# A change to a kernel

A Trainium2 kernel in Tile. Each change is traced through the code before it is run; then its result is given, and at the end why.

## The inputs

From the reference program:

~~~python
D_MODEL = 1024
BATCH = 1
SEQ = 256
DEPTH = 1
GRID_W = 64
CTX_LEN = 256
W_CONV = 1024
CONV_K = 31
W_LRU = 1024
LRU_HEADS = 8
LRU_HEAD_DIM = W_LRU // LRU_HEADS
LRU_CONV_K = 4
LRU_C = 8.0
N_GROUPS = 4
EXPERTS_PER_GROUP = 4
N_EXPERTS = N_GROUPS * EXPERTS_PER_GROUP
TOP_K_IN_GROUP = 2
D_EXPERT = 512
EPS = 1e-6
SPLITS = (W_CONV, 2 * W_CONV, 2 * W_CONV + W_LRU, 2 * W_CONV + 2 * W_LRU, 2 * W_CONV + 2 * W_LRU + D_MODEL)
REC0 = 2 * W_CONV + W_LRU
REC1 = 2 * W_CONV + 2 * W_LRU
IN_COLS = 2 * W_CONV + 2 * W_LRU + 2 * D_MODEL
kernel_name = "hybrid_conformer_rglru_hmoe_prefix_block"
~~~

The reference program's inputs, by name, type and shape:

~~~text
x: float32 [1, 256, 1024]
c: float32 [1, 1024]
ctx: float32 [1, 256, 1024]
c_ctx: float32 [1024]
w_ada: float32 [1, 1024, 6144]
b_ada: float32 [1, 6144]
g_mix: float32 [1, 1024]
w_in: float32 [1, 1024, 6144]
b_in: float32 [1, 6144]
conv_w: float32 [1, 31, 1024]
conv_b: float32 [1, 1024]
ln_g: float32 [1, 1024]
ln_b: float32 [1, 1024]
w_pa: float32 [1, 1024, 1024]
lru_conv_w: float32 [1, 4, 1024]
lru_conv_b: float32 [1, 1024]
w_r_f: float32 [1, 8, 128, 128]
b_r_f: float32 [1, 8, 128]
w_i_f: float32 [1, 8, 128, 128]
b_i_f: float32 [1, 8, 128]
lam_f: float32 [1, 1024]
w_r_b: float32 [1, 8, 128, 128]
b_r_b: float32 [1, 8, 128]
w_i_b: float32 [1, 8, 128, 128]
b_i_b: float32 [1, 8, 128]
lam_b: float32 [1, 1024]
w_pb: float32 [1, 1024, 1024]
w_o: float32 [1, 1024, 1024]
g_ffn: float32 [1, 1024]
w_grp: float32 [1, 1024, 4]
b_grp: float32 [1, 4]
w_er: float32 [1, 1024, 16]
b_er: float32 [1, 16]
w_gate: float32 [1, 16, 1024, 512]
w_up: float32 [1, 16, 1024, 512]
w_down: float32 [1, 16, 512, 1024]
g_final: float32 [1024]
~~~

## The kernel

This version passes the check below. Parts that the changes do not touch are left out, as marked.

~~~python
from contextlib import ExitStack
import concourse.bass as bass
import concourse.tile as tile
from concourse import mybir
from concourse._compat import with_exitstack
F32 = mybir.dt.float32
F32R = mybir.dt.float32r
BF = mybir.dt.bfloat16
I32 = mybir.dt.int32
AF = mybir.ActivationFunctionType
ALU = mybir.AluOpType
AX = mybir.AxisListType
PSUM = bass.MemoryType.PSUM
D = 1024
N = 256
NEXP = 16
FE = 512
EPS = 1e-6
XR0 = 3072
CAP = 64
STATIC = (8, 9, 10, 11)
NB = 15
NT = 8
# ... lines 24 to 38 stand in the diff
@with_exitstack
def hybrid_block(ctx: ExitStack, tc: tile.TileContext, a, out):
    nc = tc.nc
    in_order = [True]
    def io(ins):
        if in_order[0]:
            tc.keep_in_program_order(ins)
        return ins
    V, P, S, T = nc.vector, nc.gpsimd, nc.scalar, nc.tensor
    dma, dma2, dma3 = nc.sync.dma_start, nc.scalar.dma_start, nc.gpsimd.dma_start
    def keep_order(engines, since=0):
        for e in engines:
            before = None
            for ins in nc.cur_bb.bb.instructions[since:]:
                if ins.engine == e.engine:
                    if before is not None:
                        tc.add_manual_dep(ins, before, mybir.DependencyInfo(mybir.DependencyClass.NoSync,
                                                                            mybir.DependencyReason.DATA),
                                          reason="program order")
                    before = ins.name
    def pool(stack, name, side="left", **kw):
        return stack.enter_context(tc.tile_pool(name=name, bufs=1, side=side, **kw))
    cp = pool(ctx, "const")
    bp = pool(ctx, "big")
    wp = pool(ctx, "weights")
    front = ctx.enter_context(ExitStack())
    fp = pool(front, "front")
    ps = ctx.enter_context(tc.tile_pool(name="ps", bufs=1, space=PSUM))
    def big(shape, dt, name):
        return bp.tile(list(shape), dt, name=name, tag="b8", bufs=NB)
    def half(shape, dt=F32, name="t1"):
        return cp.tile(list(shape), dt, name=name, tag="t1", bufs=NS)
    def tmp(shape, dt=F32, name="t2"):
        return cp.tile(list(shape), dt, name=name, tag="t2", bufs=NT)
    def bank(tag, bufs, shape=(128, 512), dt=F32):
        return ps.tile(list(shape), dt, name=tag, tag=tag, bufs=bufs)
    def accum(i):
        return bank(("acca", "accb")[i % 2], 2)
    def misc(shape=(128, 512), dt=F32):
        return bank("misc", 2, shape, dt)
    def side_bank(shape=(128, 512)):
        return bank("side", 2, shape)
    def raw_tile(shape):
        return wp.tile(list(shape), F32, name="raw", tag="raw", bufs=NR)
    def bcast_rows(ap, n):
        return bass.AP(tensor=ap.tensor, offset=ap.offset, ap=[[0, 128], [1, n]])
# ... lines 85 to 89 left out
    io(dma(cc[:, :, 0], a["c"][0].rearrange("(p k) -> p k", k=8)))
    io(dma2(cc[:, :, 1], a["c_ctx"].rearrange("(p k) -> p k", k=8)))
    xin = big([128, 2, D], F32, "xin")
    xv = a["x"][0].rearrange("(b p) d -> p b d", p=128)
    io(dma(xin, xv))
    wada = a["w_ada"][0].rearrange("(p k) c -> p k c", k=8)
    jp = tmp([128, 128], I32, name="jp")
    io(P.iota(jp, pattern=[[1, 128]], base=0, channel_multiplier=-1))
    slots0 = cp.tile([128, 129], F32, name="slots0")
    io(P.iota(slots0, pattern=[[1, 129]], base=0, channel_multiplier=0,
           allow_small_or_imprecise_dtypes=True))
    slots = slots0[:, 1:129]
    ident = cp.tile([128, 128], F32, name="ident")
    io(V.tensor_scalar(ident, jp, 0.0, None, op0=ALU.is_equal))
    utri = cp.tile([128, 128], BF, name="utri")
    io(V.tensor_scalar(utri, jp, 0.0, None, op0=ALU.is_gt))
# ... lines 106 to 111 left out
    io(V.memset(inv, 1.0 / D))
# ... lines 113 to 121 left out
    io(S.activation(th, cc, AF.Tanh, scale=0.5))
    sc = fp.tile([128, 8, 32], F32, name="sc")
    io(V.memset(sc, 0.0))
    io(V.scalar_tensor_tensor(th, th, 1.0, cc, op0=ALU.add, op1=ALU.mult))
    io(V.tensor_scalar(sc[:, :, 0:2], th, 0.5, None, op0=ALU.mult))
    adas = tc.dram_tile([2, 4, 512], F32, name="adas")
    ada_w, ada_sum = {}, {}
    def ada_load(n):
        g, k = n // 8 + 1, n % 8
        ada_w[n] = raw_tile([128, 2048])
        dma(ada_w[n], wada[:, k, 2048 * g:2048 * g + 2048])
    def ada_step(n):
        g, k = n // 8, n % 8
        if k == 0:
            ada_sum[g] = misc()
        for j in range(4):
            T.matmul(ada_sum[g][32 * j:32 * j + 32, :], sc[:, k], ada_w[n][:, 512 * j:512 * j + 512],
                     start=(k == 0), stop=(k == 7))
    def ada_store(g):
        arow = tmp([128, 512], name="arow")
        S.activation(arow, ada_sum[g], AF.Copy)
        dma(adas[g], arow.rearrange("(j r) c -> j r c", r=32)[:, 0, :])
    win = a["w_in"][0]
    win_k = win.rearrange("(k p) c -> p k c", p=128)
    wsc, wraw = {}, {}
    rows = big([128, 2, D], F32, "rows")
    VI, NV, small_loads = {}, 0, []
    brows = tmp([12, 512], name="brows")
    rows3 = rows[0:3, 1]
# ... lines 151 to 157 stand in the diff
                     ("brf", a["b_r_f"].rearrange("l h d -> l (h d)")),
                     ("bif", a["b_i_f"].rearrange("l h d -> l (h d)")),
                     ("brb", a["b_r_b"].rearrange("l h d -> l (h d)")),
                     ("bib", a["b_i_b"].rearrange("l h d -> l (h d)"))):
        n = ap.shape[0]
        VI[name] = NV
        small_loads.append((rows[NV:NV + n, 0], ap))
        NV += n
    def some_small(n):
        for dst, src in small_loads[:n]:
            io(dma(dst, src))
        del small_loads[:n]
    def wload(src):
        raw = raw_tile((128, 4, 512))
        io(dma(raw, src))
        return raw
    for s4, c0 in enumerate((1024, 0, 1024, 0)):
        for i in range(2):
            wsc[s4, i] = big([128, 8, 256], F32, "wsc")
            io(dma(wsc[s4, i], wada[:, :, 1024 * i + 256 * s4:1024 * i + 256 * s4 + 256]))
            some_small(2 + 2 * (s4 > 0))
        wraw[c0, s4 // 2] = wload(win_k[:, 4 * (s4 // 2):4 * (s4 // 2) + 4, c0:c0 + 512])
        some_small(2)
    def wload(src):
        raw = raw_tile((128, 4, 512))
        io(dma(raw, src))
        return raw
    MAGIC = 0x5F3759DF
    def rsqrt(m, shape, alloc, e=V):
        y = alloc(shape, "rsy")
        t = alloc(shape, "rst")
        h = alloc(shape, "rsh")
        io(e.tensor_scalar(y.bitcast(I32), m.bitcast(I32), 1, None, op0=ALU.logical_shift_right))
        io(e.tensor_scalar(y.bitcast(I32), y.bitcast(I32), -1, MAGIC, op0=ALU.mult, op1=ALU.add))
        io(e.tensor_scalar(h, m, -0.5, None, op0=ALU.mult))
        n = shape[1]
        for _ in range(3):
            if n == 2:
                for b in range(n):
                    bs = slice(b, b + 1)
                    io(e.scalar_tensor_tensor(t[:, bs], y[:, bs], h[:, bs], y[:, bs], op0=ALU.mult, op1=ALU.mult))
                for b in range(n):
                    bs = slice(b, b + 1)
# ... lines 201 to 208 left out
        io(V.tensor_scalar(m, ssq, EPS, None, op0=ALU.add))
        return rsqrt(m, [128, 2], lambda s, n: cp.tile(s, F32, name=name + n))
    xnT = [big([128, 4, 512], F32, f"xnT{i}") for i in range(2)]
    def norm_scaled(si, src):
        xn = big([128, 2, D], F32, "xn")
        ssq = cp.tile([128, 2], F32, name=f"ssq{si}")
        for b in range(2):
            io(S.activation(xn[:, b], src[:, b], AF.Square, scale=1.0 / 32.0, accum_out=ssq[:, b:b + 1]))
        rs = row_rstd(ssq, f"rm{si}")
        for b in range(2):
            io(S.activation(xn[:, b], src[:, b], AF.Copy, scale=rs[:, b:b + 1]))
        return xn
    def norm_turned(si, xn):
        for b in range(2):
            for h in range(2):
                pt = bank("side" if si == 0 and b else "misc", 2, (128, 4, 128))
                for q in range(4):
                    t = 4 * h + q
                    io(T.transpose(pt[:, q, :], xn[:, b, 128 * t:128 * t + 128], ident))
                c0 = 256 * si + 128 * b
                io(V.tensor_copy(xnT[h][:, :, c0:c0 + 128], pt))
    xn_x = norm_scaled(1, xin)
    hxh, hxl = [], []
    for i in range(2):
        hxh.append(big([128, 4, 512], F32R, f"hxh{i}"))
        hxl.append(big([128, 4, 512], F32R, f"hxl{i}"))
    v3 = fp.tile([128, 8, 3], F32, name="v3")
    mod = fp.tile([128, 2, 2, 8], F32, name="mod")
    gsc = fp.tile([128, 2, 8], F32, name="gsc")
    def modulate(rr, c0, ts):
        hxs = {}
        for t in ts:
            hxs[t] = tmp([128, 256], name="hxt")
            io(V.tensor_scalar(hxs[t], xnT[t // 4][:, t % 4, c0:c0 + 256], gsc[:, rr, t:t + 1], mod[:, 0, rr, t:t + 1],
                               op0=ALU.mult, op1=ALU.add))
# ... lines 244 to 250 stand in the diff
            for k in range(8):
                r = 64 * (k % 2) + 32 * i
                io(T.matmul(pm[r:r + 32, :], sc[:, k], wsc[s4, i][:, k], start=(k < 2), stop=(k > 5)))
        arow = tmp([128, 256], name="arow")
        io(S.copy(arow, pm))
        return arow
    def modulation(s4, arow):
        pa = side_bank((128, 2, 2, 2))
        ts = slice(2 * s4, 2 * s4 + 2)
        for q in range(2):
            io(T.matmul(pa[:, q].rearrange("p i r -> p (i r)"), arow[:, 128 * q:128 * q + 128], rsel,
                        start=True, stop=True))
        io(V.tensor_tensor(mod[:, :, :, ts], pa.rearrange("p q i r -> p i r q"),
                        v3[:, ts, 1:3].rearrange("p q i -> p i q")[:, :, None].to_broadcast([128, 2, 2, 2]), op=ALU.add))
# ... lines 265 to 279 stand in the diff
    def mms(ops, start, stop, w=1):
        first, final = {}, {}
        n = [(i, pr) for i in range(len(ops)) for pr in ((0, 0), (0, 1) if w == 0 else (1, 0))] + \
            [(i, (1, 0) if w == 0 else (0, 1)) for i in range(len(ops))]
        for j, (i, pr) in enumerate(n):
            first.setdefault(id(ops[i][0]), j)
            final[id(ops[i][0])] = j
        for j, (i, pr) in enumerate(n):
            o, l, r = ops[i]
            ins = io(T.matmul(o, l[pr[0]], r[pr[1]], start=start and first[id(o)] == j,
                              stop=stop and final[id(o)] == j))
        return ins
    last = [None]
    def add_bias(o, i, stop=False):
        io(T.matmul(o, bsel[:, i:i + 1].to_broadcast([44, 128]), bhl, start=True, stop=stop))
    def project(act, w, c0, split=False):
        wv = w.rearrange("(k p) c -> p k c", p=128)
        o = [accum(0), accum(1)]
        for h in range(2):
            w = wsplit(wload(wv[:, 4 * h:4 * h + 4, c0:c0 + 512]))
            for bs in ((0,), (1,)) if split and h else ((0, 1),):
                for q in range(2):
                    last[0] = mms([(o[b], [x(4 * h + k, b) for x in act], w[k])
                                   for k in (2 * q, 2 * q + 1) for b in bs],
                                  start=(h + q == 0), stop=(h + q == 2))
        return o
    hx = [lambda kk, b, x=x: x[kk // 4][:, kk % 4, 256 + 128 * b:384 + 128 * b] for x in (hxh, hxl)]
    def cm(t):
        return lambda kk, b: t[:, kk, 128 * b:128 * b + 128]
    def to_cm(src, alt=False):
        pt = bank("side" if alt else "misc", 2, (128, 4, 128))
# ... lines 311 to 317 stand in the diff
        for b in range(2):
            io(S.activation(ts[b], og[c0][b], AF.Tanh, scale=0.5))
        return ts
    def glu_mul(ts, c0):
        for b in range(2):
# ... lines 323 to 341 stand in the diff
    def glu_product(c0, s4):
        mms([(og[c0][b], [x(2 * s4 + k, b) for x in hx], wglu[c0, s4][k]) for k in range(2) for b in range(2)],
            start=False, stop=(s4 == 3))
    wglu = {}
    cols = (1536, XR0, 512, XR0 + 512, 2048, 2560, 5120, 5632, 4096, 4608)
    wraws, wparts, outs = {}, {}, og
    def fetch(n):
        if n < 2 * len(cols):
            h, c0 = n % 2, cols[n // 2]
            wraws[n] = wload(win_k[:, 4 * h:4 * h + 4, c0:c0 + 512])
    def cast(n, q):
        if n < 2 * len(cols):
            wparts[n, q] = wsplit_half(wraws[n], q)
    def product(n, q):
        h, c0 = n % 2, cols[n // 2]
        turned_ = XR0 <= c0 < XR0 + D
        if h + q == 0:
            outs[c0] = [accum(t) for t in range(4 if turned_ else 2)]
            if not turned_:
                for b in range(2):
                    add_bias(outs[c0][b], c0 // 512)
        o, w = outs[c0], wparts[n, q]
        if turned_:
            last[0] = mms([(o[t], [x[:, 128 * t:128 * t + 128] for x in w[k]],
                            (hxh[h][:, 2 * q + k], hxl[h][:, 2 * q + k])) for k in range(2) for t in range(4)],
# ... lines 367 to 371 left out
    for _ in range(WARM0):
        T.matmul(warm[:, 0:128], ident, ident, start=True, stop=True)
    pms = modulation_sums(0)
    pv = side_bank((128, 8, 3))
    for t in range(8):
        io(T.transpose(pv[:, t], rows3[:, 128 * t:128 * t + 128], ident[0:3, 0:3]))
    io(V.tensor_copy(v3, pv))
    io(V.tensor_copy(bhl[0:12, :], brows))
    io(V.tensor_tensor(bhl[32:44, :], brows, bhl[0:12, :].bitcast(F32), op=ALU.subtract))
# ... lines 381 to 401 left out
    ct = big([128, 2, D], F32, "ct")
    dma(ct, a["ctx"][0].rearrange("(b p) d -> p b d", p=128))
    fetch(1)
    modulation(3, pms)
    pv = side_bank((128, 8, 64))
    for t in range(8):
        T.transpose(pv[:, t, 0:NV], rows[0:NV, 0, 128 * t:128 * t + 128], ident[0:NV, 0:NV])
    vt = fp.tile([128, 8, NV], F32, name="vt")
    S.activation(vt, pv[:, :, 0:NV], AF.Copy)
    def vec(name, t, off=0):
        i = VI[name] + off
        return vt[:, t, i:i + 1]
# ... lines 414 to 416 left out
    def constants():
# ... lines 418 to 420 left out
        yield
        V.scalar_tensor_tensor(ab, mx, 2.0, lam, op0=ALU.mult, op1=ALU.add)
        yield
        V.tensor_scalar(ab, ab, 87.0, None, op0=ALU.min)
        yield
        V.memset(sx, 1.0)
        yield
        V.memset(ng, 0.0)
        yield
        for j in range(6, -1, -1):
            st_ = float(2 ** j)
            V.tensor_scalar(gt, ab, st_ * LN2_HI, None, op0=ALU.is_ge)
            yield
            V.scalar_tensor_tensor(ab, gt, -st_ * LN2_HI, ab, op0=ALU.mult, op1=ALU.add)
            yield
            V.scalar_tensor_tensor(ng, gt, st_, ng, op0=ALU.mult, op1=ALU.add)
            yield
            V.tensor_scalar(gt, gt, 2.0 ** -st_ - 1.0, 1.0, op0=ALU.mult, op1=ALU.add)
            yield
            V.tensor_tensor(sx, sx, gt, op=ALU.mult)
            yield
        V.scalar_tensor_tensor(ab, ng, LN2_HI - LN2, ab, op0=ALU.mult, op1=ALU.add)
        yield
        V.tensor_scalar(ee, ab, -1.0 / 10, 1.0, op0=ALU.mult, op1=ALU.add)
        yield
        for j in range(9, 0, -1):
            V.tensor_tensor(ee, ee, ab, op=ALU.mult)
            yield
            V.tensor_scalar(ee, ee, -1.0 / j, 1.0, op0=ALU.mult, op1=ALU.add)
            yield
        V.tensor_tensor(ee, ee, sx, op=ALU.mult)
        yield
        V.tensor_scalar(zz, ee, 2.0, None, op0=ALU.add)
        yield
        V.reciprocal(zz, zz)
        yield
        V.tensor_tensor(zz, zz, ee, op=ALU.mult)
        yield
        V.tensor_tensor(z2, zz, zz, op=ALU.mult)
        yield
        V.tensor_scalar(pol, z2, 1.0 / 17.0, 1.0 / 15.0, op0=ALU.mult, op1=ALU.add)
        yield
        for cf in (13, 11, 9, 7, 5, 3, 1):
            V.tensor_tensor(pol, pol, z2, op=ALU.mult)
            yield
            V.tensor_scalar(pol, pol, 1.0 / cf, None, op0=ALU.add)
            yield
        V.tensor_tensor(pol, pol, zz, op=ALU.mult)
        yield
        V.scalar_tensor_tensor(pol, pol, 2.0, mx, op0=ALU.mult, op1=ALU.add)
        yield
        V.tensor_scalar(n8, pol, -8.0, None, op0=ALU.mult)
        yield
        V.tensor_scalar(p4, pol, 4.0, None, op0=ALU.mult)
        yield
        V.tensor_scalar(lnh, vt[:, :, VI["ln_g"]:VI["ln_g"] + 2], 0.5, None, op0=ALU.mult)
        yield
    consts = constants()
# ... lines 479 to 491 left out
    PAT = "b" * (sum(L0) + sum(L1)) + "r" * NR + "wwww" + "b" * L2
    groups = [("s", 0, 2), ("s", 2, 2)] + [("d", r, 4 if r == 8 else 2) for r in RANKS]
    chunks = []
    for g, (_, _, ne) in enumerate(groups):
        for key, kk in ((0, 8), (1, 8), (2, 4)):
            for h in range(2):
                for i in range(ne):
                    chunks.append((g, key, i, h, kk))
# ... lines 500 to 502 left out
    def chunk_tile(m):
        nxt[1] += 1
        kind = PAT[(nxt[1] - 1) % len(PAT)]
        if kind == "b":
            return big([128, m, 2048 // m], F32, "ew")
        tag, bufs = {"r": ("raw", NR), "w": ("ws", 4)}[kind]
        return wp.tile([128, m, 2048 // m], F32, name="ew", tag=tag, bufs=bufs)
    def load_chunk(p, key, i, h, kk, idx=None):
        m = kk // 2
        t = wt[p, key, i, h] = chunk_tile(m)
        if idx is None:
            src = wex[key][STATIC[groups[p][1] + i]].rearrange("(p k) c -> p k c", k=kk)
            return dma(t, src[:, m * h:m * h + m, :])
        return P.indirect_dma_start(out=t.rearrange("p k c -> p (k c)"), out_offset=None,
                                    in_=wex[key].rearrange("e (r k) c -> (e r) (k c)", k=m),
                                    in_offset=bass.IndirectOffsetOnAxis(ap=idx[:, i, h:h + 1], axis=0))
    def next_items():
# ... lines 520 to 522 left out
        for i in range(2):
# ... lines 524 to 532 left out
            for src, dst in ((posl, pd), (w16, wd)):
                V.tensor_tensor(q, src, sb, op=ALU.mult)
# ... lines 535 to 540 left out
    def load(n, event=None):
        for c in chunks[nxt[0]:nxt[0] + n]:
            kind, r, ne = groups[c[0]]
            ins = load_chunk(*c, idx=None if kind == "s" else idxd[:, r:r + ne])
# ... lines 545 to 547 left out
    yc = big([128, 8, 256], F32, "yc")
    yl = big([128, 8, 256], F32, "yl")
    gT = big([128, 8, 256], F32, "gT")
    wrec = [[a["w_r_f"][0], a["w_i_f"][0]], [a["w_r_b"][0], a["w_i_b"][0]]]
    gws, xrs, xcs, las, lts = {}, {}, {}, {}, {}
    def gate_weights(g):
        gws[g] = big([128, 2, 2, 4, 128], F32, "gw")
        for d in range(2):
            for m in range(2):
                dma(gws[g][:, d, m], wrec[d][m][4 * g:4 * g + 4].rearrange("h i j -> i h j"))
    def branch_in(g):
        o = outs[XR0 + 512 * g]
        xrs[g] = [tmp([128, 2, 256], name="xr") for _ in range(4)]
        for t in range(4):
            S.activation(xrs[g][t].rearrange("p s n -> p (s n)"), o[t], AF.Identity, bias=vec("bxr", 4 * g + t))
    def branch_conv(g):
        xc = xcs[g] = big([128, 4, 2, 256], F32, "xc")
        for t in range(4):
            ct_ = 4 * g + t
            xr = xrs[g][t]
            S.activation(xc[:, t], xr, AF.Identity, scale=vec("lcw", ct_, 2), bias=vec("lcb", ct_))
            for j, (o0, o1) in ((0, (2, 256)), (1, (1, 256)), (3, (0, 255))):
                xo = xc[:, t, :, o0:o1]
                V.scalar_tensor_tensor(xo, xr[:, :, o0 + j - 2:o1 + j - 2], vec("lcw", ct_, j), xo,
                                       op0=ALU.mult, op1=ALU.add)
    def gate_product(g, d, m, t, dst):
        o1 = side_bank()
        T.matmul(o1, gws[g][:, d, m, t], xcs[g][:, t].rearrange("p s n -> p (s n)"), start=True, stop=True)
        i = VI["brf"] + 2 * d + m
        S.activation(dst, o1, AF.Sigmoid, bias=vt[:, 4 * g + t, i:i + 1])
    def decay(g, d, ts):
        if 0 in ts:
            las[g, d] = big([128, 4, 512], F32, "la")
            lts[g, d] = big([128, 4, 512], F32, "lt")
        la, lt = las[g, d], lts[g, d]
        for t in ts:
            gate_product(g, d, 0, t, la[:, t])
            S.activation(lt[:, t], la[:, t], AF.Tanh, scale=p4[:, 4 * g + t, d:d + 1])
    def exps(g, d):
        for t in range(4):
            la = las[g, d][:, t]
            S.activation(la, la, AF.Exp, scale=n8[:, 4 * g + t, d:d + 1])
    def roots(g, d):
# ... lines 591 to 603 stand in the diff
            ct_ = 4 * g + t
            if d == 0:
                hh = tmp([128, 256])
                V.tensor_tensor_scan(hh, la[:, t, 0:256], lt[:, t, 0:256], 0.0, op0=ALU.mult, op1=ALU.add)
                V.tensor_tensor_scan(yl[:, ct_], la[:, t, 256:512], lt[:, t, 256:512], hh[:, 255:256],
                                     op0=ALU.mult, op1=ALU.add)
            else:
                hh = tmp([128, 512])
                V.tensor_tensor_scan(hh[:, 0:256][:, ::-1], la[:, t, 0:256][:, ::-1],
# ... lines 613 to 619 stand in the diff
        if part == 0:
            gel[h] = [tmp([128, 512]) for _ in range(2)]
        for b in range(2):
            q2 = gel[h][b]
            if part == 0:
                S.activation(q2, oy[b], AF.Square)
                P.tensor_scalar(q2, q2, 0.044715, 1.0, op0=ALU.mult, op1=ALU.add)
            if part == 1:
                V.tensor_tensor(q2, q2, oy[b], op=ALU.mult)
            if part == 2:
                S.activation(q2, q2, AF.Tanh, scale=0.7978845608028654)
            if part == 3:
                V.scalar_tensor_tensor(q2, q2, 1.0, oy[b], op0=ALU.add, op1=ALU.mult)
            if part == 4:
                S.activation(gT[:, 4 * h:4 * h + 4, 128 * b:128 * b + 128], to_cm(q2, b == 1), AF.Copy, scale=0.5)
    def gate_end(i, h):
        if i not in tg:
            tg[i] = big([128, 2, D], F32, f"tga{i}")
# ... lines 638 to 660 stand in the diff
            gates[1] = glu_tanh(1536)
        elif part == 1:
            glu_mul(gates[1], 512)
        else:
            glu(1, gates[1])
    parts = ((0, 1), (2, 3))
    actions = {
# ... lines 668 to 674 stand in the diff
    def do(n, i):
        for f, args in todo.get(4 * n + i, ()):
            f(*args)
    traced = len(nc.cur_bb.bb.instructions)
    for n in range(2 * len(cols)):
        fetch(n + 2)
        if n == 1:
# ... lines 682 to 707 stand in the diff
            wr = cp.tile([128, 8, 20], F32, name="wr")
            br20 = cp.tile([128, 20], F32, name="br20")
            for t, ap in ((wr[:, :, 0:4], a["w_grp"][0].rearrange("(k p) c -> p k c", p=128)),
                          (wr[:, :, 4:20], a["w_er"][0].rearrange("(k p) c -> p k c", p=128)),
                          (br20[:, 0:4], bcast_rows(a["b_grp"][0], 4)), (br20[:, 4:20], bcast_rows(a["b_er"][0], 16))):
                after(dma(t, ap), last[0])
        if 2 <= n < 18:
            if n < 17:
                ada_load(n - 1)
            ada_step(n - 2)
        if n in (10, 18):
            ada_store(n // 10 - 1 if n == 10 else 1)
    in_order[0] = False
# ... lines 721 to 728 stand in the diff
        P.tensor_tensor(prods[-1], gT[:, t:t + 2], yl[:, t:t + 2], op=ALU.mult)
    mh = big([128, 8, 256], F32R, "mh")
    ml = big([128, 8, 256], F32R, "ml")
    for t in range(0, 8, 2):
        S.activation(mh[:, t:t + 2], prods[t // 2], AF.Copy)
        P.tensor_tensor(ml[:, t:t + 2], prods[t // 2], mh[:, t:t + 2].bitcast(F32), op=ALU.subtract)
    xt = big([128, 2, D], F32, "xt")
    after(dma(xt, xv), last[0])
    ev_hx = last[0]
    load(sum(L0), ev_hx)
    load(L1[0], ev_hx)
    pmn = misc((128, 256))
    for t in range(8):
        T.matmul(pmn, inv, yc[:, t], start=(t == 0), stop=(t == 7))
    pvr = misc((128, 256))
    for t in range(8):
        V.tensor_tensor(yc[:, t], yc[:, t], pmn, op=ALU.subtract)
        q2 = tmp([128, 256])
        S.activation(q2, yc[:, t], AF.Square)
        T.matmul(pvr, inv, q2, start=(t == 0), stop=(t == 7))
    lm = tmp([128, 256], name="lm")
    V.tensor_scalar(lm, pvr, EPS, None, op0=ALU.add)
    ly = rsqrt(lm, [128, 256], lambda s, n: tmp(s, name=n))
    ah = big([128, 8, 256], F32R, "ah")
    al = big([128, 8, 256], F32R, "al")
    for t in range(8):
        V.tensor_tensor(yc[:, t], yc[:, t], ly, op=ALU.mult)
        w2 = tmp([128, 256])
        S.activation(w2, yc[:, t], AF.Identity, scale=lnh[:, t, 0:1], bias=lnh[:, t, 1:2])
        t2 = tmp([128, 256])
        S.activation(t2, w2, AF.Tanh)
# ... lines 760 to 766 stand in the diff
        ob = project((cm(mh), cm(ml)), a["w_pb"][0], 512 * h)
        load(L1[1 + h], last[0])
        for b in range(2):
            V.scalar_tensor_tensor(mg[:, b, hs], tg[1][:, b, hs], 1.0, ob[b], op0=ALU.add, op1=ALU.mult)
    ev_pb = last[0]
    adv = adas.rearrange("g j c -> (g j c)")
    rw1 = big([128, 2, D], F32, "rw1")
    gt1, sc2 = rw1[:, 0], rw1[:, 1]
    gt2 = cp.tile([128, D], F32, name="gt2")
    rows6, brow6, gain6 = (tmp([6, 512], name=n) for n in ("rows6", "brow6", "gain6"))
    V.memset(gain6, 1.0)
    after(dma(gain6[4:6], a["g_ffn"][0].rearrange("(h c) -> h c", c=512)), ev_pb)
    bada = a["b_ada"][0, 2048:6144]
    for i, r in enumerate((0, 3, 2)):
        for dst, src in ((brow6, bada), (rows6, adv)):
            after(dma(dst[2 * i:2 * i + 2], src[1024 * r:1024 * r + 1024].rearrange("(h c) -> h c", c=512)), ev_pb)
    one6 = cp.tile([6, 1], F32, name="one6")
    V.tensor_tensor(one6, ident[0:6, 4:5], ident[0:6, 5:6], op=ALU.add)
    V.tensor_tensor(rows6, rows6, brow6, op=ALU.add)
    V.scalar_tensor_tensor(rows6, rows6, one6, gain6, op0=ALU.add, op1=ALU.mult)
    S.activation(bhl[0:6, :], rows6, AF.Copy)
    V.tensor_tensor(bhl[32:38, :], rows6, bhl[0:6, :].bitcast(F32), op=ALU.subtract)
    for i, dst in enumerate((gt1, gt2, sc2)):
        for h in range(2):
            po = side_bank()
# ... lines 792 to 794 left out
    after(dma(gf8, a["g_final"].rearrange("(k c) -> k c", c=128)), ev_pb)
    sh8 = cp.tile([128, 8], F32, name="sh8")
    shb = cp.tile([128, 8], F32, name="shb")
    for dst, src in ((shb, bada), (sh8, adv)):
        after(dma(dst, src[1024:2048].rearrange("(p k) -> p k", k=8)), ev_pb)
    V.tensor_tensor(sh8, sh8, shb, op=ALU.add)
    shk = tmp([8, 128], name="shk")
    shkb = tmp([8, 128], name="shkb")
    for dst, src in ((shkb, bada), (shk, adv)):
        after(dma(dst, src[1024:2048].rearrange("(k p) -> k p", p=128)), ev_pb)
    V.tensor_tensor(shk, shk, shkb, op=ALU.add)
    psh = side_bank((128, 8))
    T.transpose(psh, shk, ident[0:8, 0:8])
    shT = cp.tile([128, 8], F32, name="shT")
    V.tensor_copy(shT, psh)
    psr = side_bank((128, 20))
    for k in range(8):
        T.matmul(psr, shT[:, k:k + 1].to_broadcast([128, 128]), wr[:, k], start=(k == 0), stop=(k == 7))
    V.tensor_tensor(br20, br20, psr, op=ALU.add)
    gh = big([128, 8, 256], F32R, "gh")
    gl = big([128, 8, 256], F32R, "gl")
    for h in range(2):
        hs = slice(512 * h, 512 * h + 512)
        oa = project((cm(ah), cm(al)), a["w_pa"][0], 512 * h)
        load(L1[3 + h], last[0])
        for b in range(2):
# ... lines 821 to 824 left out
            S.activation(t3, to_cm(mg[:, b, hs]), AF.Copy, scale=0.5)
            sl = (slice(None), slice(4 * h, 4 * h + 4), slice(128 * b, 128 * b + 128))
            S.activation(gh[sl], t3, AF.Copy)
            V.tensor_tensor(gl[sl], t3, gh[sl].bitcast(F32), op=ALU.subtract)
    ssq2 = cp.tile([128, 2, 2], F32, name="ssq2")
    xsh = big([128, 2, 8, 128], F32R, "xsh")
    xsl = big([128, 2, 8, 128], F32R, "xsl")
    lg20 = cp.tile([128, 2, 20], F32, name="lg20")
    def stay_warm(n):
        t = accum(1)
        for _ in range(n):
            tc.keep_in_program_order(T.matmul(t[:, 0:128], ident, ident, start=True, stop=True))
    plg = [None, None]
    for h in range(2):
        hs = slice(512 * h, 512 * h + 512)
        oo = project((cm(gh), cm(gl)), a["w_o"][0], 512 * h, split=True)
        for b in range(2):
# ... lines 842 to 848 left out
            S.activation(t2, xt[:, b, hs], AF.Square, scale=1.0 / 32.0, accum_out=ssq2[:, b, h:h + 1])
            if h == 0:
                plg[b] = side_bank((128, 20))
            else:
                stay_warm(WARM[b])
            for k in range(4 * h, 4 * h + 4):
                tc.keep_in_program_order(T.matmul(plg[b], xsT[:, k % 4], wr[:, k], start=(k == 0), stop=(k == 7)))
            xk = xs.rearrange("t (p k) -> t k p", k=8)
            ps_ = slice(64 * h, 64 * h + 64)
            S.activation(xsh[:, b, :, ps_], xk, AF.Copy)
            P.tensor_tensor(xsl[:, b, :, ps_], xk, xsh[:, b, :, ps_].bitcast(F32), op=ALU.subtract)
    front.close()
    ep = pool(ctx, "experts")
    eps.append(ep)
# ... lines 863 to 871 left out
    def small(shape, name, dt=F32):
        return rp.tile([128] + shape, dt, name=name)
    def onehot(dst, at, n):
        m = at.shape[2]
# ... lines 876 to 881 left out
    def gather(dst, sg, ns, kb, first=False):
        pr = side_bank((128, ns))
        for b in range(2):
            ins = T.matmul(pr, r2s[b].to_broadcast([128, 128]), sg[:, b].bitcast(F32), start=(b == 0), stop=(b == 1))
# ... lines 886 to 889 left out
        for k0 in range(0, 8, kb):
            pt = bank("accb", 2, (128, kb, ns)) if first and k0 // kb % 2 else misc((128, kb, ns))
            for k in range(k0, k0 + kb):
                i = 0
                for b in range(2):
                    for src in (xsh, xsl):
                        ins = T.matmul(pt[:, k - k0], src[:, b, k, :], sg[:, b], start=(i == 0), stop=(i == 3))
# ... lines 897 to 900 left out
            for k in range(k0, k0 + kb):
                S.activation(dst[:, k], dst[:, k], AF.Identity, bias=sh8[:, k:k + 1])
    def gathered(*parts, first=False):
        sg = tmp([128, 2, 256], F32R, name="sg")
        c = 0
        for at, n in parts:
            onehot(sg[:, :, c:c + n * at.shape[2]], at, n)
            c += n * at.shape[2]
        hg = big([128, 8, 256], F32, "hg")
        gather(hg, sg, 256, 2, first)
        return sg, hg
# ... lines 912 to 918 left out
    pin(V.tensor_tensor(rk, rk, eq, op=ALU.add))
    place = small([10, 4], "place")
    pin(V.tensor_reduce(place, rk, op=ALU.add, axis=AX.X))
# ... lines 922 to 930 left out
    pc = side_bank((128, 3, 16))
    stay_warm(WARM[2])
    tc.keep_in_program_order(T.matmul(pc[:, 0], utri, mk16[:, 0], start=True, stop=True))
    tc.keep_in_program_order(T.matmul(pc[:, 1], onesb, mk16[:, 0], start=True, stop=False))
    tc.keep_in_program_order(T.matmul(pc[:, 1], utri, mk16[:, 1], start=False, stop=True))
    tc.keep_in_program_order(T.matmul(pc[:, 2], onesb, mk16[:, 0], start=True, stop=False))
    tc.keep_in_program_order(T.matmul(pc[:, 2], onesb, mk16[:, 1], start=False, stop=True))
# ... lines 938 to 943 left out
    V.tensor_reduce(gmx, gl4, op=ALU.max, axis=AX.X)
    gd = small([2, 4], "gd")
    V.tensor_tensor(gd, gl4, gmx[:, :, None].to_broadcast([128, 2, 4]), op=ALU.subtract)
    S.activation(gd, gd, AF.Tanh, scale=-0.5)
    V.tensor_scalar(gd, gd, 1.0, None, op0=ALU.add)
    V.reciprocal(gd, gd)
    pg = small([2], "pg")
    V.tensor_reduce(pg, gd, op=ALU.add, axis=AX.X)
    V.tensor_scalar(pg, pg, 2.0, -4.0, op0=ALU.mult, op1=ALU.add)
    V.reciprocal(pg, pg)
    V.tensor_scalar(pg, pg, 0.25, None, op0=ALU.mult)
# ... lines 955 to 959 left out
    V.tensor_reduce(dd, es, op=ALU.add, axis=AX.X)
    S.activation(dd, dd, AF.Tanh, scale=-0.5)
    V.tensor_tensor(sgn, sgn, dd[:, :, :, None].to_broadcast(e44), op=ALU.mult)
    V.tensor_tensor(sgn, two[:, :, 1:5], sgn, op=ALU.subtract)
# ... lines 964 to 968 left out
    P.iota(iota16, pattern=[[1, 16]], base=-16, channel_multiplier=0, allow_small_or_imprecise_dtypes=True)
    row0 = ep.tile([128, 2], F32, name="row0")
    P.iota(row0, pattern=[[1, 2]], base=4096, channel_multiplier=2, allow_small_or_imprecise_dtypes=True)
# ... lines 972 to 981 left out
    V.tensor_reduce(rank, gr, op=ALU.add, axis=AX.X)
# ... lines 983 to 994 left out
    for src, dsts in ((pos, ((posd[:, :, 0:2], 0), (posd[:, :, 4:14], 2))), (w16, ((wd12, 0),))):
        V.tensor_tensor(sq, selb, src[:, :, None].to_broadcast([128, 2, 12, 16]), op=ALU.mult)
        for dst, r in dsts:
            V.tensor_reduce(dst, sq[:, :, r:r + dst.shape[2]], op=ALU.add, axis=AX.X)
    V.tensor_scalar(posd[:, :, 2:4], posd[:, :, 0:2], -float(CAP), None, op0=ALU.add)
    done = small([16], "done")
    V.tensor_scalar(done, rank, 2.0, float(CAP), op0=ALU.is_lt, op1=ALU.mult)
    V.tensor_scalar(done, done, float(CAP), None, op0=ALU.add)
    few = small([16], "few")
    for r, d in ((8.0, -float(CAP // 2)), (12.0, float(CAP // 2))):
        V.tensor_scalar(few, rank, r, d, op0=ALU.is_ge, op1=ALU.mult)
        V.tensor_tensor(done, done, few, op=ALU.add)
    rem = ep.tile([128, 16], F32, name="rem")
    V.tensor_tensor(rem, pc[:, 2], done, op=ALU.subtract)
    posl = ep.tile([128, 2, 16], F32, name="posl")
    V.tensor_tensor(posl, pos, done[:, None].to_broadcast([128, 2, 16]), op=ALU.subtract)
# ... lines 1011 to 1019 left out
    gfin = pool(ctx, "late").tile([128, D], F32, name="gfin")
    def count(i):
        return nc.values_load(cint[0:1, i:i + 1], min_val=0, max_val=N)
    def to_slots(st, sg):
        pst = misc((128, 2, 128))
        for b in range(2):
            T.transpose(pst[:, b, :], sg[:, b].bitcast(F32), ident)
        V.tensor_copy(st, pst)
    def swiglu(t1, ac, g, u, n):
        S.activation(t1[:n], g, AF.Tanh, scale=0.5)
# ... lines 1030 to 1032 left out
    def scatter(od, st, ws, sums):
        yvs = [tmp([128, 512], name="yv") for _ in range(2)] if sums else [None, None]
        for c in range(2):
# ... lines 1036 to 1039 left out
            if not sums:
                yh, yl = (tmp([128, 512], F32R, name=n) for n in ("yh", "yl"))
                S.activation(yh, yv, AF.Copy)
                V.tensor_tensor(yl, yv, yh.bitcast(F32), op=ALU.subtract)
                add(c, [(st, yh), (st, yl)])
# ... lines 1045 to 1049 left out
    def add(c, ops):
        cs = slice(512 * c, 512 * c + 512)
        for b in range(2):
            po = side_bank()
            for i, (s_, y) in enumerate(ops):
                T.matmul(po, s_[:, b, :], y, start=(i == 0), stop=(i == len(ops) - 1))
            V.tensor_tensor(xt[:, b, cs], xt[:, b, cs], po, op=ALU.add)
    ssq3 = cp.tile([128, 2, 2], F32, name="ssq3")
    def square(b, h):
        t2 = tmp([128, 512])
        S.activation(t2, xt[:, b, 512 * h:512 * h + 512], AF.Square, scale=1.0 / 32.0, accum_out=ssq3[:, b, h:h + 1])
    def up(p, ne, key, sls):
        o = [accum(j) for j in range(len(sls))]
        n = 128 // ne
        for k in range(8):
            for j, sl in enumerate(sls):
                for i in range(ne):
                    T.matmul(o[j][n * i:n * i + n, :], sl(i, k), wt[p, key, i, k // 4][:, k % 4, :],
# ... lines 1068 to 1071 left out
    def down(p, ne, at, final=True):
        od = [accum(1), accum(1)]
        n = 128 // ne
        for h in range(2):
            for c in range(2):
                for k in (2 * h, 2 * h + 1):
                    for i in range(ne):
                        T.matmul(od[c][n * i:n * i + n, :], at[:, k, n * i:n * i + n],
# ... lines 1080 to 1083 left out
    def turned(ac, n):
        pt = misc((128, 4, 128))
        for q in range(4):
            T.transpose(pt[:, q, :n], ac[:n, q, :], ident[:n, :n])
        return pt[:, :, :n]
    def slot_weights(sg, w):
        ne = w.shape[2]
        n = 128 // ne
        ws = eps[0].tile([128, 1], F32, name="ws", tag="ws", bufs=3)
        pw = side_bank((128, ne))
        for b in range(2):
            T.matmul(pw, sg[:, b].bitcast(F32), w[:, b], start=(b == 0), stop=(b == 1))
# ... lines 1096 to 1098 left out
    def run(p, ne, sls):
        acs = []
        for og, ou in zip(up(p, ne, 0, sls), up(p, ne, 1, sls)):
            t1, ac = tmp([128, 512], name="t1"), tmp([128, 4, 128], name="ac")
            swiglu(t1, ac, og, ou, 128)
            acs.append(ac)
        return acs
    def finish(p, ne, ac, sg, ws, final=True, sums=False):
        at = tmp([128, 4, 128], name="at")
        S.activation(at, turned(ac, 128), AF.Copy)
        st = half([128, 2, 128], F32R, name="st")
        to_slots(st, sg)
# ... lines 1111 to 1113 left out
    def extra_pair():
        pd, wd, idx = next_items()
        sg, hg = gathered((pd, C2))
        s2 = tmp([128, 2, 2, CAP], F32R, name="s2")
        V.tensor_copy(s2, sg.rearrange("t b (i s) -> t b i s", i=2)[:, :, :, 0:CAP].bitcast(F32))
# ... lines 1119 to 1124 left out
    def group(p, parts):
        kind, r, ne = groups[p]
        w = (wst if kind == "s" else wd12)[:, :, r:r + ne]
        acs = run(p, ne, [columns(hg, c, 128 // ne, 128 // ne) for _, hg, c in parts])
        def rest():
            for j, (sg, _, c) in enumerate(parts):
                sl = sg[:, :, c:c + 128]
                finish(p, ne, acs[j], sl, slot_weights(sl, w), j == len(parts) - 1,
                       p + 1 == len(groups) and j == len(parts) - 1)
# ... lines 1134 to 1141 left out
    def parts_of(p):
        kind, r, _ = groups[p]
        key, c = slot_of[kind, r]
        if key not in made:
            made[key] = gathered(*places[key])
        return [(*made[key], x) for x in ((0, C2) if (kind, r) == ("d", 0) else (c,))]
    def gains():
        for h in range(2):
            pg_ = side_bank()
            for k in range(4):
                T.matmul(pg_[:, 128 * k:128 * k + 128], ident[0:8, 4 * h + k:4 * h + k + 1].to_broadcast([8, 128]), gf8,
                         start=True, stop=True)
            S.activation(gfin[:, 512 * h:512 * h + 512], pg_, AF.Copy)
    parts = parts_of(0)
    for p in range(len(groups)):
        then = group(p, parts)
        if p + 1 == len(groups):
            gains()
            then()
        else:
            parts = parts_of(p + 1)
            then()
    with tc.If(count(0) > 0):
        extra_pair()
        with tc.If(count(0) > 2):
            extra_pair()
            with tc.If(count(0) > 4):
                extra_pair()
                with tc.If(count(0) > 6):
                    extra_pair()
    ms3 = cp.tile([128, 2], F32, name="ms3")
    V.scalar_tensor_tensor(ms3, ssq3[:, :, 0], EPS, ssq3[:, :, 1], op0=ALU.add, op1=ALU.add)
    ov_ = out[0].rearrange("(b p) d -> p b d", p=128)
    xg = [tmp([128, 512], name="xg") for _ in range(4)]
    for h in range(2):
        hs = slice(512 * h, 512 * h + 512)
        P.tensor_tensor(xg[h], xt[:, 0, hs], gfin[:, hs], op=ALU.mult)
    r3 = rsqrt(ms3, [128, 2], lambda s, n: cp.tile(s, F32, name="r3" + n))
    for h in range(2):
        hs = slice(512 * h, 512 * h + 512)
        V.scalar_tensor_tensor(xg[2 + h], xt[:, 1, hs], r3[:, 1:2], gfin[:, hs], op0=ALU.mult, op1=ALU.mult)
# ... lines 1183 to 1189 stand in the diff
def kernel(**inputs):
    import numpy as _np
    import concourse.bacc as _bacc
    from concourse.bass_utils import run_bass_kernel_spmd as _run
    nc = _bacc.Bacc("TRN2", target_bir_lowering=False, num_devices=1)
    arrays, aps = {}, {}
    for name in _INS:
# ... lines 1197 to 1202 stand in the diff
    r = _run(nc, [arrays], core_ids=[0])
    return r.results[0]["out_0_dram"]
~~~

## The check

Each version is built for the chip and then run in the instruction-level simulator with its race detector on. The run must end, and the outputs must be finite and agree with the reference within bounds. A version can fail by a data race, a semaphore race, a deadlock, NaN or inf, wrong values, a read of memory that it has not written, or a refusal by the build. The simulator fills memory that was never written with NaN and refuses most reads of bytes that still belong to an earlier tile. Tile gives a tile its slot at its first write; tiles of one tag take their slots in the order in which the code first writes them, while other ready work may be reordered; a deadlock over slots is found when the kernel is built. The race detector takes semaphore waits and drains, with what follows from them, as order. Queue order serves between TensorE's matmuls and transposes, except in the row-tile case below; on another engine it does not order a compute instruction's write after an earlier compute instruction's read, whatever the distance. It also counts as data races, when nothing orders them, two engines on one PSUM bank and 32-partition quadrant, reads included; two matmuls from different row tiles of one tiling mode into one bank and quadrant; and two Pool instructions in which different Q7 cores both read or both write the same 16 partitions, the cores being counted from each operand's start partition. Most reads of SBUF or PSUM bytes last written under another tensor's name are refused, padding included.

## Change 1, to the kernel above

~~~diff
--- before.py
+++ after.py
@@ -24,15 +24,13 @@
 NS = 2
 WARM = (4, 4, 8, 3)
 NR = 3
+ROW = 96
 L0 = (1, 1)
 L1 = (2, 1, 1, 0, 4)
 L2 = 1
 WARM0 = 36
-PLAN = "4:Z 7:V 17:X0 18:C0 22:R000 23:R010 24:U 24:R001 25:G 29:E00 29:R011 29:E01 30:Q00 31:Q01 31:X1 32:I011 34:I000 36:C1 36:I001 37:S000 39:I010 39:N00 40:S001 42:R100 43:R101 43:R110 44:S011 44:R111 45:N01 45:S010 46:N02 46:E11 48:N03 49:N04 50:N10 50:N11 50:E10 52:N12 52:Q10 53:N13 56:I100 57:Q11 58:I101 60:T10 61:N14 61:S101 62:S100 64:I111 65:T11 68:I110 70:S111 71:S110 78:T00"
+PLAN = "4:Z 7:V 8:W0 8:F0 9:F1 10:W1 11:K0 12:F2 14:K1 15:F3 17:X0 18:C0 18:K2 20:K3 22:R000 23:R010 24:U 24:R001 25:G 27:W2 27:F4 28:F5 29:E00 29:R011 29:E01 30:Q00 30:W3 31:Q01 31:X1 31:K4 32:I011 33:F6 34:I000 36:C1 36:I001 36:K5 37:S000 38:F7 39:I010 39:N00 40:S001 42:R100 43:R101 43:R110 44:S011 44:R111 44:K6 45:N01 45:S010 46:N02 46:E11 48:N03 48:K7 49:N04 50:N10 50:N11 50:E10 52:N12 52:Q10 53:N13 56:I100 57:Q11 58:I101 60:T10 61:N14 61:S101 62:S100 64:I111 65:T11 68:I110 70:S111 71:S110 78:T00"
 GW1 = 9
-FILL = (0, 15, 27, 0, 8, 0, 44, 32, 1, 0, 17, 7, 17, 6, 23, 0, 16, 5, 28, 9)
-SHARE = ((0, 0), (0, 0), (0, 0), (0, 0), (1, 1), (0, 0), (0, 0), (1, 2), (1, 0), (2, 0), (0, 0), (0, 0), (2, 2), (0, 0), (2, 1), (1, 1), (1, 1), (1, 0), (2, 0), (0, 2), (2, 2))
-DRIVE = (('10', '00'), ('00', '00'), ('00', '00'), ('00', '00'))
 RANKS = (2, 4, 0, 8, 6)
 LN2 = 0.6931471805599453
 LN2_HI = 355.0 / 512.0
@@ -151,7 +149,7 @@
     small_loads.append((rows3[0:1], a["g_mix"]))
     small_loads.append((rows3[1:3], a["b_ada"][0, 0:2048].rearrange("(r c) -> r c", c=D)))
     small_loads.append((brows, a["b_in"][0].rearrange("(r c) -> r c", c=512)))
-    for name, ap in (("conv_w", a["conv_w"][0]), ("conv_b", a["conv_b"]), ("ln_g", a["ln_g"]),
+    for name, ap in (("conv_b", a["conv_b"]), ("ln_g", a["ln_g"]),
                      ("ln_b", a["ln_b"]), ("lcw", a["lru_conv_w"][0]), ("lcb", a["lru_conv_b"]),
                      ("bxr", a["b_in"][:, XR0:XR0 + D]),
                      ("lam_f", a["lam_f"]), ("lam_b", a["lam_b"]),
@@ -244,7 +242,7 @@
             io(S.activation(hxh[t // 4][:, t % 4, c0:c0 + 256], hxs[t], AF.Copy))
         for t in ts:
             hi, lo = (x[t // 4][:, t % 4, c0:c0 + 256] for x in (hxh, hxl))
-            io((P if rr and t % 2 else V).tensor_tensor(lo, hxs[t], hi.bitcast(F32), op=ALU.subtract))
+            io(V.tensor_tensor(lo, hxs[t], hi.bitcast(F32), op=ALU.subtract))
     def modulation_sums(s4):
         pm = misc((128, 256))
         for i in range(2):
@@ -265,15 +263,11 @@
         io(V.scalar_tensor_tensor(gsc[:, :, ts], mod[:, 1, :, ts], 1.0,
                                v3[:, None, ts, 0].to_broadcast([128, 2, 2]), op0=ALU.add, op1=ALU.mult))
         modulate(0, 256, (2 * s4, 2 * s4 + 1))
-    lo_share = [(1, 1)]
     def wsplit_half(raw, q):
         w = wp.tile([128, 2, 2, 512], F32R, name="ws", tag="ws", bufs=4)
         src = raw[:, 2 * q:2 * q + 2]
         S.activation(w[:, 0], src, AF.Copy)
-        n = lo_share[0][q]
-        for e, ks in ((V, slice(0, n)), (P, slice(n, 2))):
-            if ks.stop > ks.start:
-                io(e.tensor_tensor(w[:, 1, ks], src[:, ks], w[:, 0, ks].bitcast(F32), op=ALU.subtract))
+        io(V.tensor_tensor(w[:, 1], src, w[:, 0].bitcast(F32), op=ALU.subtract))
         return [(w[:, 0, k], w[:, 1, k]) for k in range(2)]
     def wsplit(raw):
         return wsplit_half(raw, 0) + wsplit_half(raw, 1)
@@ -311,7 +305,26 @@
         for q in range(4):
             T.transpose(pt[:, q, :], src[:, 128 * q:128 * q + 128], ident)
         return pt
-    zpad = []
+    zd = tc.dram_tile([2, 128, 4, 4 * ROW + 8], F32, name="zd")
+    z4s, csw, cps = {}, {}, {}
+    def conv_fetch(t):
+        z4s[t] = big([128, 4, 4 * ROW], F32, "z4")
+        src = zd[t // 4, :, t % 4, 0:4 * ROW].rearrange("(i c) x -> c i x", i=4)
+        for r in range(4):
+            dma3(z4s[t][32 * r:32 * r + 32], bass.AP(tensor=src.tensor, offset=src.offset + r, ap=src.ap))
+    def conv_weights(u):
+        csw[u] = big([128, 2, 4, 8, 32], F32, "csw")
+        dma(csw[u], a["conv_s"][:, 2 * u:2 * u + 2])
+    def conv(t):
+        if t % 2 == 0:
+            cps[t // 2] = side_bank((128, 2, 256))
+        o = cps[t // 2][:, t % 2]
+        z = z4s[t].rearrange("p i (r w) -> p i r w", r=4)
+        for m in range(8):
+            for i in range(4):
+                T.matmul(o[32 * i:32 * i + 32], csw[t // 2][:, t % 2, i, m], z[:, i, :, 4 * m:4 * m + 64],
+                         start=(m == 0), stop=(m == 7))
+        S.activation(yc[:, t], o, AF.Identity, bias=vec("conv_b", t))
     og = {}
     def glu_tanh(c0):
         ts = [tmp([128, 512]) for _ in range(2)]
@@ -323,19 +336,15 @@
             io(V.scalar_tensor_tensor(ts[b], ts[b], 1.0, og[c0][b], op0=ALU.add, op1=ALU.mult))
     zs = []
     def pads(h):
-        zs.append(big([128, 4, 4, 94], F32, f"zpad{h}"))
+        zs.append(big([128, 4, 4, ROW], F32, f"zpad{h}"))
         P.memset(zs[h][:, :, :, 0:15], 0.0)
-        P.memset(zs[h][:, :, :, 79:94], 0.0)
+        P.memset(zs[h][:, :, :, 79:ROW], 0.0)
     def glu(h, ts):
         z = zs[h]
         for b in range(2):
             S.activation(z[:, :, 2 * b:2 * b + 2, 15:79],
                          to_cm(ts[b], b == 1).rearrange("p q (r w) -> p q r w", r=2), AF.Copy, scale=0.5)
-        zpad.append(z)
-        for q in range(4):
-            t = 4 * h + q
-            S.activation(yc[:, t].rearrange("p (r w) -> p r w", r=4), z[:, q, :, 0:64], AF.Identity,
-                         scale=vec("conv_w", t, 0), bias=vec("conv_b", t))
+        dma3(zd[h, :, :, 0:4 * ROW], z.rearrange("p q r w -> p q (r w)"))
     def glu_split(c0, h):
         for q in range(2):
             wglu[c0, 2 * h + q] = wsplit_half(wraw[c0, h], q)
@@ -591,13 +600,12 @@
         S.activation(lts[g, d], lts[g, d], AF.Sqrt)
     def drive(g, d, ts):
         la, lt, xc = las[g, d], lts[g, d], xcs[g]
-        e1, e2 = ((P, V)[int(x)] for x in DRIVE[2 * g + d][ts[0] // 2])
         for t in ts:
             sg = tmp([128, 512])
             gate_product(g, d, 1, t, sg)
-            e1.tensor_tensor(sg, sg, xc[:, t].rearrange("p s n -> p (s n)"), op=ALU.mult)
+            V.tensor_tensor(sg, sg, xc[:, t].rearrange("p s n -> p (s n)"), op=ALU.mult)
             V.scalar_tensor_tensor(lt[:, t], la[:, t], 1.0, lt[:, t], op0=ALU.add, op1=ALU.mult)
-            e2.tensor_tensor(lt[:, t], lt[:, t], sg, op=ALU.mult)
+            V.tensor_tensor(lt[:, t], lt[:, t], sg, op=ALU.mult)
     def scan(g, d, ts):
         la, lt = las[g, d], lts[g, d]
         for t in ts:
@@ -613,7 +621,7 @@
                                      lt[:, t, 0:256][:, ::-1], 0.0, op0=ALU.mult, op1=ALU.add)
                 V.tensor_tensor_scan(hh[:, 256:512][:, ::-1], la[:, t, 256:512][:, ::-1],
                                      lt[:, t, 256:512][:, ::-1], hh[:, 0:1], op0=ALU.mult, op1=ALU.add)
-                P.tensor_tensor(yl[:, ct_], yl[:, ct_], hh[:, 256:512], op=ALU.add)
+                V.tensor_tensor(yl[:, ct_], yl[:, ct_], hh[:, 256:512], op=ALU.add)
     gel, tg = {}, {}
     def gelu(h, part):
         oy = outs[2048 + 512 * h]
@@ -638,23 +646,6 @@
         og = outs[4096 + 1024 * i + 512 * h]
         for b in range(2):
             S.activation(tg[i][:, b, 512 * h:512 * h + 512], og[b], AF.Tanh, scale=0.5)
-    def taps():
-        for h in range(2):
-            for j in range(1, 31):
-                for t in range(4 * h, 4 * h + 4):
-                    while h >= len(zpad):
-                        yield False
-                    yo = yc[:, t].rearrange("p (r w) -> p r w", r=4)
-                    V.scalar_tensor_tensor(yo, zpad[h][:, t % 4, :, j:j + 64], vec("conv_w", t, j), yo,
-                                           op0=ALU.mult, op1=ALU.add)
-                    yield True
-    conv = taps()
-    def fill(n, i):
-        k = (FILL[n] + 3 - i) // 4
-        while k > 0 and next(conv, False):
-            k -= 1
-            for _ in range(3):
-                next(consts, None)
     gates = {}
     def glu1(part):
         if part == 0:
@@ -668,7 +659,8 @@
         "V": lambda: glu1(0), "U": lambda: glu1(1), "G": lambda: glu1(2), "Z": lambda: glu(0, gs),
         "X": branch_in, "C": branch_conv, "E": exps, "Q": roots, "N": gelu, "T": gate_end,
         "R": lambda g, d, i: decay(g, d, parts[i]), "I": lambda g, d, i: drive(g, d, parts[i]),
-        "S": lambda g, d, i: scan(g, d, parts[i])}
+        "S": lambda g, d, i: scan(g, d, parts[i]),
+        "F": conv_fetch, "W": conv_weights, "K": conv}
     todo = {}
     for where, what in (w.split(":") for w in PLAN.split()):
         todo.setdefault(int(where), []).append((actions[what[0]], [int(x) for x in what[1:]]))
@@ -682,26 +674,21 @@
             ada_load(0)
         if n == 2:
             gate_weights(0)
-        if n == 4:
-            for _ in consts:
-                pass
+        if n < 4:
+            for _ in range(23):
+                next(consts, None)
         if n == 5:
             pads(1)
         if n == GW1:
             gate_weights(1)
-        lo_share[0] = SHARE[n]
         do(n, 0)
-        fill(n, 0)
         cast(n + 1, 0)
         do(n, 1)
-        fill(n, 1)
         product(n, 0)
         cast(n + 1, 1)
         do(n, 2)
-        fill(n, 2)
         product(n, 1)
         do(n, 3)
-        fill(n, 3)
         if n == 0:
             pads(0)
             context_rows()
@@ -721,8 +708,6 @@
     keep_order((T, S, nc.sync))
     keep_order((V, P), traced)
     gate_end(0, 1)
-    for _ in conv:
-        pass
     prods = []
     for t in range(0, 8, 2):
         prods.append(tmp([128, 2, 256]))
@@ -760,7 +745,6 @@
         V.scalar_tensor_tensor(t2, t2, 1.0, w2, op0=ALU.add, op1=ALU.mult)
         S.activation(ah[:, t], t2, AF.Copy)
         P.tensor_tensor(al[:, t], t2, ah[:, t].bitcast(F32), op=ALU.subtract)
-    lo_share[0] = (2, 0)
     mg = tg[1]
     for h in range(2):
         hs = slice(512 * h, 512 * h + 512)
@@ -1183,7 +1167,7 @@
         dma(ov_[:, 1, hs], xg[2 + h])
         S.activation(xg[h], xg[h], AF.Copy, scale=r3[:, 0:1])
         dma2(ov_[:, 0, hs], xg[h])
-_INS = ["x", "c", "ctx", "c_ctx", "w_ada", "b_ada", "g_mix", "w_in", "b_in", "conv_w", "conv_b", "ln_g", "ln_b",
+_INS = ["x", "c", "ctx", "c_ctx", "w_ada", "b_ada", "g_mix", "w_in", "b_in", "conv_b", "ln_g", "ln_b",
         "w_pa", "lru_conv_w", "lru_conv_b", "w_r_f", "b_r_f", "w_i_f", "b_i_f", "lam_f", "w_r_b", "b_r_b",
         "w_i_b", "b_i_b", "lam_b", "w_pb", "w_o", "g_ffn", "w_grp", "b_grp", "w_er", "b_er", "w_gate", "w_up",
         "w_down", "g_final"]
@@ -1197,6 +1181,15 @@
         v = _np.ascontiguousarray(inputs[name])
         arrays[f"in_{name}_dram"] = v
         aps[name] = nc.dram_tensor(f"in_{name}_dram", v.shape, mybir.dt.from_np(v.dtype), kind="ExternalInput").ap()
+    cw = _np.zeros((4, 32, 8, 4, 8, 32), _np.float32)
+    taps = _np.zeros((32, D), _np.float32)
+    taps[:31] = inputs["conv_w"][0]
+    taps = taps.reshape(8, 4, 8, 4, 32)
+    for c in range(32):
+        cw[:, c, :, :, :, c] = taps[..., c].transpose(1, 2, 3, 0)
+    cw = cw.reshape(128, 8, 4, 8, 32)
+    arrays["in_conv_s_dram"] = cw
+    aps["conv_s"] = nc.dram_tensor("in_conv_s_dram", cw.shape, F32, kind="ExternalInput").ap()
     out = nc.dram_tensor("out_0_dram", (1, N, D), F32, kind="ExternalOutput").ap()
     with tile.TileContext(nc, schedule_with_timeline_sim=True) as tc:
         hybrid_block(tc, aps, out)
~~~

### Trace

1. The diff in order.
   - Constants: ROW=96; a new PLAN with F (conv_fetch), W (conv_weights) and K (conv) entries; FILL, SHARE and DRIVE go.
   - small_loads loses the 31 conv_w rows, so NV shrinks.
   - modulate, wsplit_half, drive and the backward scan put all their elementwise work on V.
   - New DRAM tile zd [2,128,4,392]; new tag-b8 tiles "z4" (6144 B) and "csw" (8192 B); a "side" PSUM tile cps [128,2,256]; 32 matmuls per conv(t).
   - pads uses 96 columns. glu stores zpad to zd by dma3 and no longer writes yc.
   - taps and fill go; the constants generator is run 23 steps at a time for n<4.
   - Host side: conv_s replaces conv_w.

2. small_loads: 3 entries plus conv_b, ln_g, ln_b, lcw, lcb, bxr, lam_f, lam_b and four gate biases. NV = 1+1+1+4+1+1+1+1+4 = 15. ln_g and ln_b stay adjacent for lnh. `some_small` slices past the end harmlessly. Only rows 0:15 are transposed, and those are loaded.

3. Do the weights match the taps? `taps.reshape(8,4,8,4,32)` is (m,r,t,i,c), and transpose(1,2,3,0) gives (r,t,i,m), matching `cw[:, c, :, :, :, c]`. Partition 32r+c therefore holds tap 4m+r of channel 128t+32i+c. z4 partition 32r+c holds zd[32i+c, x+r]. The matmul at 4m..4m+63 sums z[w+4m+r]; tap 31 is zero. The values agree.

4. Is zd read where it is unwritten? The store covers columns 0:384. The fetch offset `src.offset + r` with 384 columns reaches column 386 for r=3, so columns 384..386 are copied without having been written. They land in z4 columns 381..383. The matmul's largest column is 3·96+28+63=379, so the sums never use them. The copying DMA still reads unwritten DRAM, so this is a live suspicion at run time.

5. PSUM flags in conv: each i writes its own quadrant 32i..32i+31, with start at m=0. The start of t+1 clears bits in the quadrants of t, whose group has ended; only bits are cleared, not data, by the Trainium skill's page on PSUM. cps fills exactly 2 KiB, one bank. It stays live from K(2u) to K(2u+1), leaving one of the two "side" banks for everything else.

6. Tag b8 has NB=15 slots. Is there room for the new tiles? First the early stretch, around step 10 (n=2): hxh and hxl (4), csw0, z4_0, z4_1, gw0, csw1 make 9, and yc at K0 makes 10. That fits; xnT and the context rows are finished by the product of XR0.

7. By step 23: hx 4, yc, gw0, xc0 (C0 at 18), zpad1 (pads at n==5), la00, lt00 (R000), la01, lt01 (R010) make 12. K3 at 20 has released csw1 and z4_3. G at 25 stores zpad1, which frees it: 11.

8. Next allocations: W2 at 27 makes 12, F4 13, F5 at 28 makes 14, W3 at 30 makes 15. K4 at 31 frees z4_4 (14), and F6 at 33 takes it (15). All 15 slots are held at the start of n=9.

9. Can any of those be released before step 36 without new slots?
   - hx is read by `product` up to the last n.
   - gw0 and xc0 are read by I001 (36) and I010 (39).
   - la00/lt00 wait for S000 (37) and S001 (40), la01/lt01 for S011 (44) and S010 (45).
   - yc lives on.
   - csw2 and z4_5 wait for K5, csw3 and z4_6 for K6.

   Nothing is free before K5.

10. At n=9, `if n == GW1: gate_weights(1)` runs before `do(n, 0)`: gw1 is the 16th tile. Then "36:C1 36:I001 36:K5" runs in that order. branch_conv(1) makes xc1, the 17th, first written by `S.activation(xc[:, t], xr, ...)`. Both need slots that only K5's PE reads of csw2 and z4_5 return.

11. Could PE run K5 ahead while ACT waits for xc1? `keep_order((T, S, nc.sync))` chains each of these engines in code order, so K5's matmuls follow those of I001 on PE. I001 is drive(0,0,(2,3)), with two gate_product calls, each taking a side bank evacuated by `S.activation(dst, o1, AF.Sigmoid, ...)`. One side bank is held by cps[2] (K4 written, K5 still to come). The t=2 product takes the other. The t=3 product needs it back, which requires the t=2 Sigmoid. That Sigmoid sits on ACT behind C1's write of xc1.

12. The loop closes: xc1's write on ACT waits for a b8 slot; the slots wait for K5 on PE; K5 sits behind I001 t=3; that waits for a side bank; that bank waits for a Sigmoid behind xc1's write. V and Pool cannot break it, since none of the 15 holders is released by their work alone before this point.

13. Is the count consistent with the passing code? There the same moment held hx 4, yc, zpad0, zpad1, gw0, xc0 and four la/lt tiles, 13; gw1 and xc1 made exactly 15. yl at 37 then took gw0's slot, released by PE at I010 without V. The old version was exactly full; the new one has four conv tiles where two pads stood, so it is two over. The hidden lines could only add holders.

14. Remaining places: V doing all the lo subtractions is legal SBUF work. The constants are fully drained if 92 steps cover them: 1 visible early yield plus about 4, 35, 2, 18, 5, 1, 14 and 5 is about 85, with a few hidden lines. The 3-D moving operand [128,4,64] carries 256 columns for a 256-column output, which fits the bank.

15. Ranking: the slot cycle at n=9 depends only on pinned orders and slot counts, and it is met while the kernel is built. The read of zd's unwritten columns would arise only in the simulator afterwards. The forecast is a deadlock over the b8 slots, found at the build.

Verdict before the run: it deadlocks (chance of passing: 9 in 100).

### Result

The version deadlocked.

~~~text
DeadlockException: Deadlock detected!
Tile gw_1537 (needed by I-1538, InstDMACopy from kernel.py::566) is waiting for a slot of tag 'b8' of pool 'big' (bufs=15); all of that tag's slots are held by csw_1318, csw_1385, gw_778, hxh0_174, hxh1_176, hxl0_175, hxl1_177, la_1197, la_1219, lt_1198, lt_1220, xc_1072, yc_575, z4_1333, z4_1479.
Tile side_1567 (needed by I-1568, InstMatmult from kernel.py::584) is waiting for a slot of tag 'side' (without tag= or offset=, a tile's tag is its name) of pool 'ps' (bufs=2); all of that tag's slots are held by side_1420, side_1560.
If the tiles on a line above must be live at the same time, raise bufs= for their tag or give some of them another tag.
  line 1194, in kernel: with tile.TileContext(nc, schedule_with_timeline_sim=True) as tc:
~~~

## Trying a fix

Steps 8 to 12 found it: gw_1537 lacks a b8 slot, and side_1567 finds side_1420 (cps[2]) and side_1560 held. Moving K5 alone would leave too many conv tiles at plan entry 43 (R110), so K5 to K7 all precede n=9. Step 4's zd overread is mended too.

~~~diff
--- before.py
+++ after.py
@@ -30,5 +30,5 @@
 L2 = 1
 WARM0 = 36
-PLAN = "4:Z 7:V 8:W0 8:F0 9:F1 10:W1 11:K0 12:F2 14:K1 15:F3 17:X0 18:C0 18:K2 20:K3 22:R000 23:R010 24:U 24:R001 25:G 27:W2 27:F4 28:F5 29:E00 29:R011 29:E01 30:Q00 30:W3 31:Q01 31:X1 31:K4 32:I011 33:F6 34:I000 36:C1 36:I001 36:K5 37:S000 38:F7 39:I010 39:N00 40:S001 42:R100 43:R101 43:R110 44:S011 44:R111 44:K6 45:N01 45:S010 46:N02 46:E11 48:N03 48:K7 49:N04 50:N10 50:N11 50:E10 52:N12 52:Q10 53:N13 56:I100 57:Q11 58:I101 60:T10 61:N14 61:S101 62:S100 64:I111 65:T11 68:I110 70:S111 71:S110 78:T00"
+PLAN = "4:Z 7:V 8:W0 8:F0 9:F1 10:W1 11:K0 12:F2 14:K1 15:F3 17:X0 18:C0 18:K2 20:K3 22:R000 23:R010 24:U 24:R001 25:G 27:W2 27:F4 28:F5 29:E00 29:R011 29:E01 30:Q00 30:W3 31:Q01 31:X1 31:K4 32:I011 33:F6 34:I000 34:K5 34:F7 35:K6 35:K7 36:C1 36:I001 37:S000 39:I010 39:N00 40:S001 42:R100 43:R101 43:R110 44:S011 44:R111 45:N01 45:S010 46:N02 46:E11 48:N03 49:N04 50:N10 50:N11 50:E10 52:N12 52:Q10 53:N13 56:I100 57:Q11 58:I101 60:T10 61:N14 61:S101 62:S100 64:I111 65:T11 68:I110 70:S111 71:S110 78:T00"
 GW1 = 9
 RANKS = (2, 4, 0, 8, 6)
@@ -310,7 +310,7 @@
     def conv_fetch(t):
         z4s[t] = big([128, 4, 4 * ROW], F32, "z4")
-        src = zd[t // 4, :, t % 4, 0:4 * ROW].rearrange("(i c) x -> c i x", i=4)
         for r in range(4):
-            dma3(z4s[t][32 * r:32 * r + 32], bass.AP(tensor=src.tensor, offset=src.offset + r, ap=src.ap))
+            src = zd[t // 4, :, t % 4, r:r + 4 * ROW - 4].rearrange("(i c) x -> c i x", i=4)
+            dma3(z4s[t][32 * r:32 * r + 32, :, 0:4 * ROW - 4], src)
     def conv_weights(u):
         csw[u] = big([128, 2, 4, 8, 32], F32, "csw")
~~~

K5 returns csw2 and z4_5 before F7 asks; K6 and K7 return the rest before gw1. Then hx 4, yc, gw0, xc0, four la/lt, gw1 and xc1 make 13, yl 14, and R110 reaches 14 of 15. Each fetch now reads zd columns at most 382, and the matmuls read z4 at most to 379. Left-out lines and simulator faults that the deadlock hid, in the new DRAM round trip or the column-tiled sums, remain the risk. Chance of passing: 77 in 100.

The patched version passed the check.

The pass confirms that finishing the convolution before n=9 clears the build's deadlock; the patched version was not run on a chip. It cures the fault and keeps the change whole. It gives up room for overlap: F7 now stands one step before K7, not ten. No run tested the zd hunk alone, so it is not proven to be needed. With it, zd's 8 spare columns (`4 * ROW + 8`) serve nothing.

## Why change 1 failed

No slot of the tag is free when `gw1` and then `xc1` ask, and the code's `keep_order` calls pin K5, whose reads would return two, behind work that waits for `xc1`'s write. Before the change, the convolution ran as VectorE taps over pads; beside `yc`, which both versions hold, it held one slot of the tag by n=9 and no "side" bank, so both requests there could be met.

On a chip. The build stops while the instructions are being ordered, so no program exists and nothing reaches a chip.

The trace in hindsight. The forecast was right. Three details are false, and none bears on the cycle. Step 1 puts all the elementwise work of the named functions on VectorE, but the Copy activations of `modulate` and `wsplit_half` and the Sigmoid that `drive` calls stay on ScalarE; only Pool's share moved. Step 9 lets csw3 go at K6, but `conv(7)` reads `csw[3]` too, so it is held until K7 at 48. Step 13 counts zpad0 as live in the passing code at n=9, but FILL adds up to 126 taps by the end of n=7, and only the first 120 read zpad0. That version therefore held 12 tiles there, 14 with gw1 and xc1, and yl could take the fifteenth slot without waiting for gw0's; it was not exactly full, and one pad stood where the four conv tiles now stand. The changed version's 17 tiles for 15 slots remain right.

Steps 8 to 12, apart from step 9's slip on csw3, decided it, and the message bears out their count and their second tag. The result settles the doubt of step 11, whether K5 could run ahead.

Step 4's suspicion, the copy of zd columns 384..386, was never met by a run, since the build stopped first. The patched version lacks that read: the fetch takes `r:r + 4 * ROW - 4`, so for r=3 the last column is 382.

Step 6 (xnT and context rows done) and step 14 (constants drained) rested partly on left-out lines.

To carry over. When a change adds tiles to a shared tag, count the live tiles at each later allocation, and check whether the instruction that frees a slot is pinned behind one that waits for it, including through a second tag such as a held PSUM bank.
